# A change to a kernel

A Trainium2 kernel in Tile for eight cores. Each change is traced through the code before it is run; then its result is given, and at the end why.

## The inputs

From the reference program:

~~~python
D_MODEL = 1024
BATCH = 1
SEQ = 512
DEPTH = 2
MIX_WIDTH = D_MODEL
A_HEADS = 6
A_QK_DIM = 32
A_V_DIM = 2 * A_QK_DIM
A_WIDTH = A_HEADS * A_V_DIM
POOL_WINDOWS = (2, 4, 8, 16)
POOL_GROUP_DIM = 64
POOL_GROUPS = len(POOL_WINDOWS)
POOL_WIDTH = POOL_GROUPS * POOL_GROUP_DIM
C_HEADS = 6
C_KV_GROUPS = 2
C_HEADS_PER_GROUP = C_HEADS // C_KV_GROUPS
C_HEAD_DIM = 64
C_WIDTH = C_HEADS * C_HEAD_DIM
C_KV_WIDTH = C_KV_GROUPS * C_HEAD_DIM
CMP_BLOCK = 32
CMP_STRIDE = 16
SEL_BLOCK = 64
N_SEL = 16
WINDOW = 512
N_BRANCH = 3
FORCED_SCORE = 1.0e4
D_FF = 4 * D_MODEL
ROPE_THETA = 10000.0
LN_EPS = 1e-5
RMS_EPS = 1e-6
ALPHA = (2 * DEPTH) ** 0.25
BETA = (8 * DEPTH) ** -0.25
Q_BLOCK = 128
NSA_Q_BLOCK = 64
N_IN = sum(IN_SPLITS)
kernel_name = "hymba_diffattn_pool_nsa_deepnorm"
_drawn_inputs = setup_float32
def setup_float32(seed: int = 0) -> dict:
    key = jax.random.key(0)
    ks = jax.random.split(key, 22)
    def nrm(k, shape, s):
        return jax.random.normal(k, shape, jnp.float32) * s
    return {
        'x': nrm(ks[0], (BATCH, SEQ, D_MODEL), 1.0),
        'w_in': nrm(ks[1], (DEPTH, D_MODEL, N_IN), D_MODEL ** -0.5),
        'lam_q1': nrm(ks[2], (DEPTH, A_QK_DIM), 0.1),
        'lam_k1': nrm(ks[3], (DEPTH, A_QK_DIM), 0.1),
        'lam_q2': nrm(ks[4], (DEPTH, A_QK_DIM), 0.1),
        'lam_k2': nrm(ks[5], (DEPTH, A_QK_DIM), 0.1),
        'subln_g': 1.0 + nrm(ks[6], (DEPTH, A_V_DIM), 0.02),
        'w_pool': nrm(ks[7], (DEPTH, POOL_GROUPS, POOL_GROUP_DIM, POOL_GROUP_DIM), POOL_GROUP_DIM ** -0.5),
        'pool_scale': 1.0 + nrm(ks[8], (DEPTH, POOL_WIDTH), 0.1),
        'cmp_pe_k': nrm(ks[9], (DEPTH, CMP_BLOCK, C_HEAD_DIM), 0.1),
        'cmp_pe_v': nrm(ks[10], (DEPTH, CMP_BLOCK, C_HEAD_DIM), 0.1),
        'w_cmp_k': nrm(ks[11], (DEPTH, CMP_BLOCK, C_HEAD_DIM, C_HEAD_DIM), (CMP_BLOCK * C_HEAD_DIM) ** -0.5),
        'w_cmp_v': nrm(ks[12], (DEPTH, CMP_BLOCK, C_HEAD_DIM, C_HEAD_DIM), (CMP_BLOCK * C_HEAD_DIM) ** -0.5),
        'w_out': nrm(ks[13], (DEPTH, MIX_WIDTH, D_MODEL), BETA * MIX_WIDTH ** -0.5),
        'ln1_g': 1.0 + nrm(ks[14], (DEPTH, D_MODEL), 0.02),
        'ln1_b': nrm(ks[15], (DEPTH, D_MODEL), 0.02),
        'w_up': nrm(ks[16], (DEPTH, D_MODEL, D_FF), D_MODEL ** -0.5),
        'w_down': nrm(ks[17], (DEPTH, D_FF, D_MODEL), BETA * D_FF ** -0.5),
        'ln2_g': 1.0 + nrm(ks[18], (DEPTH, D_MODEL), 0.02),
        'ln2_b': nrm(ks[19], (DEPTH, D_MODEL), 0.02),
    }
def setup_float32(seed=0):
    import zlib
    import numpy as np
    out = dict(_drawn_inputs(seed))
    spreads = {}
    factors = {'lam_q1': 2.785,
     'lam_k1': 3.65,
     'lam_q2': 4.552,
     'subln_g': 8.0,
     'pool_scale': 2.735,
     'cmp_pe_k': 8.0,
     'cmp_pe_v': 3.469}
    for name, (base, spread) in spreads.items():
        noise = np.random.default_rng([zlib.crc32(name.encode()), seed]).standard_normal(out[name].shape)
        drawn = base * np.exp(spread * noise) if base else spread * noise
        out[name] = __import__('jax').numpy.asarray(drawn.astype(out[name].dtype))
    for name, factor in factors.items():
        out[name] = (out[name] * factor).astype(out[name].dtype)
    return out
def setup_inputs():
    return {k: jnp.asarray(v).astype(jnp.bfloat16) for k, v in setup_float32(0).items()}
~~~

## The kernel

This version passes the check below.

~~~python
import math
import ml_dtypes
import numpy as np
from concourse import mybir
import concourse.bass as bass
BF = mybir.dt.bfloat16
F32 = mybir.dt.float32
AF = mybir.ActivationFunctionType
OP = mybir.AluOpType
AX = mybir.AxisListType
T = 512
D = 1024
DEPTH = 2
ALPHA = (2 * DEPTH) ** 0.25
LN_EPS = 1e-5
RMS_EPS = 1e-6
NEG = -1e30
BIG = 3.0e38
GROUPS = [list(range(8))]
def input_shard_spec():
    eight = ("core_a", "core_b", "hbm")
    return {
        "w_up": (None, None, eight),
        "w_down": (None, eight, None),
    }
class InOrder:
    def __init__(self, tc, eng):
        self._tc, self._eng = tc, eng
    def __getattr__(self, name):
        fn = getattr(self._eng, name)
        def call(*a, **k):
            ins = fn(*a, **k)
            self._tc.keep_in_program_order(ins)
            return ins
        return call
class Packer:
    def __init__(self):
        self.parts, self.off, self.w = [], {}, 0
    def add(self, name, arr):
        arr = np.asarray(arr, np.float32)
        arr = arr.reshape(arr.shape[0], arr.shape[1], -1) if arr.ndim > 2 else arr
        self.off[name] = (self.w, arr.shape[-1])
        self.parts.append(arr)
        self.w += arr.shape[-1]
    def array(self):
        return np.concatenate(self.parts, axis=-1)
def per_core_tables():
    pk = Packer()
    c = np.arange(8)[:, None, None]
    i = (np.arange(128) % 64)[None, :, None]
    tq = 8 * i + c
    low = (np.arange(128) < 64)[None, :, None]
    def tab(dim):
        inv = 1.0 / (10000.0 ** (np.arange(0, dim, 2, dtype=np.float64) / dim))
        ang = tq * inv[None, None, :]
        return np.cos(ang), np.sin(ang)
    ca, sa = tab(32)
    cc, sc = tab(64)
    cos = np.where(low, np.concatenate([ca] * 4, -1), np.concatenate([cc] * 2, -1))
    sin = np.where(low, np.concatenate([-sa, sa, -sa, sa], -1), np.concatenate([-sc, sc], -1))
    qs = np.where(low, 32.0 ** -0.5, 64.0 ** -0.5)
    pk.add("cosk", cos)
    pk.add("sink", sin)
    pk.add("cosq", cos * qs)
    pk.add("sinq", sin * qs)
    r = np.arange(8)[:, None]
    def mask(tqq, n):
        tk = (8 * np.arange(n)[None, :] + r).reshape(1, 1, 8 * n)
        return np.where(tk <= tqq, 0.0, NEG)
    q32 = (np.arange(128) % 32)[None, :, None]
    pk.add("mLo", mask(8 * q32 + c, 32))
    pk.add("mHi", mask(8 * (q32 + 32) + c, 64))
    pk.add("mC", mask(tq, 64))
    n = np.arange(32)[None, None, :]
    okc = (16 * n + 31 <= tq) & (n < 31)
    pk.add("mCmp", np.where(okc, 0.0, NEG))
    pk.add("okr", (tq >= 31).astype(np.float32))
    p = np.arange(128)
    pr, pj = p // 16, p % 16
    M = np.zeros((8, 128, 4, 4, 64), np.float32)
    inv = np.zeros((8, 128, 2, 64), np.float32)
    q = np.arange(64)
    for cc_ in range(8):
        tqq = 8 * q + cc_
        for g, w in enumerate((2, 4, 8, 16)):
            cnt = np.minimum(tqq + 1, w)
            for kt in range(4):
                tkk = 8 * (16 * kt + pj) + pr
                inw = (tkk[:, None] <= tqq[None, :]) & (tkk[:, None] > tqq[None, :] - w)
                M[cc_, :, kt, g, :] = inw - cnt[None, :] * (tkk[:, None] == tqq[None, :])
            inv[cc_, (g % 2) * 64:(g % 2) * 64 + 64, g // 2, :] = 1.0 / cnt[None, :]
    pk.add("M", M.reshape(8, 128, -1))
    return pk.array().astype(ml_dtypes.bfloat16), pk.off, inv.reshape(8, 128, 128)
def const_tables():
    pk = Packer()
    p = np.arange(128)
    pk.add("ident", np.eye(128, dtype=np.float32))
    pk.add("mA", (p[:, None] // 32 == np.arange(4)[None, :]).astype(np.float32))
    hh, qq = p // 64, p % 32
    col = np.arange(64)
    pk.add("eyeA", ((hh[:, None] == col[None, :] // 32) & (qq[:, None] == col[None, :] % 32)).astype(np.float32))
    pk.add("bones", (p[:, None] // 64 == p[None, :] // 64).astype(np.float32) / 64.0)
    tt, aa = np.arange(64) // 16, np.arange(64) % 16
    sel = (p[:, None, None] % 16 == aa[None, None, :]) & (tt[None, None, :] == np.arange(4)[None, :, None])
    pk.add("sel", sel.astype(np.float32).reshape(128, 256))
    pair = (p[:, None] % 64 == p[None, :] % 64).astype(np.float32) / 1024.0
    return pk.array().astype(ml_dtypes.bfloat16), pk.off, pair
def kernel(tc, ins, outs):
    nc = tc.nc
    out = outs[0]
    V, A, G, PE, SP = (InOrder(tc, e) for e in (nc.vector, nc.scalar, nc.gpsimd, nc.tensor, nc.sync))
    pcb, pco, invt = per_core_tables()
    cb, co, pairt = const_tables()
    pc_d = nc.inline_tensor(pcb, name="pc_tab")
    inv_d = nc.inline_tensor(np.ascontiguousarray(invt, np.float32), name="inv_tab")
    cb_d = nc.inline_tensor(cb, name="const_tab")
    pair_d = nc.inline_tensor(np.ascontiguousarray(pairt, np.float32), name="pair_tab")
    nc.scalar.preload_act_table_set("natural_log_exp_and_others")
    pid = nc.sync.partition_id()
    with tc.sbuf_pool(name="sb", bufs=1) as sb, tc.sbuf_pool(name="wk", bufs=1) as wk, \
            tc.psum_pool(name="ps", bufs=1) as psp:
        cnt = [0]
        def S(shape, dt=BF, name=None):
            return sb.tile(shape, dt, name=name)
        BUFS = {"hr": 2, "xT": 2, "zb": 2, "Pt": 7, "PTC": 4, "PTA": 3, "Dg": 5, "rq": 4, "sm": 4, "rcp": 4}
        def W(shape, dt=BF, tag="w"):
            cnt[0] += 1
            return wk.tile(shape, dt, name=f"{tag}{cnt[0]}", tag=tag, bufs=BUFS.get(tag, 1))
        def P(nm, tag="S", dt=F32):
            cnt[0] += 1
            return psp.tile([128, 512 if dt == F32 else 1024], dt, name=f"P{nm}_{cnt[0]}", tag=f"b{tag}", bufs={"S": 3, "T": 3, "O": 2}[tag])
        xb = S([128, 512], name="xb")
        xv = ins["x"][0].rearrange("(i r) (n c) -> r n i c", r=8, n=2)
        for n in range(2):
            SP.dma_start(out=xb[64 * n:64 * n + 64, :], in_=xv[bass.ds(pid, 1), n].rearrange("o i c -> (o i) c"))
        ct = S([128, cb.shape[1]], name="ct")
        A.dma_start(out=ct[:], in_=cb_d[:, :])
        wT0 = S([128, 2, 8, 160], name="wT0")
        for h in range(2):
            v = ins["w_in"][0][:, 1280 * h:1280 * h + 1280].rearrange("(k p) (s c) -> s p k c", p=128, s=8)
            SP.dma_start(out=wT0[:, h], in_=v[bass.ds(pid, 1)].rearrange("o p k c -> (o p) k c"))
        wg = S([128, 2, 8, 18], name="wg")
        for l in range(DEPTH):
            A.dma_start(out=wg[:, l], in_=ins["w_in"][l].rearrange("(k p) c -> p k c", p=128)[:, :, 2560:2578])
        pct = S([128, pcb.shape[2]], name="pct")
        def C(name):
            o, w = co[name]
            return ct[:, o:o + w]
        def PC(name):
            o, w = pco[name]
            return pct[:, o:o + w]
        ident = C("ident")
        lamt = S([128, 4, 2, 32], name="lamt")
        prow = S([16, 64], name="prow")
        qrow = S([16, 128], name="qrow")
        wc = S([128, 2, 2, 4, 64], name="wc")
        invc = S([128, 2, 64], F32, name="invc")
        pairM = S([128, 128], F32, name="pairM")
        wpool = S([128, 2, 2, 64], name="wp")
        lamp = S([128, 2, 2, 32], F32, name="lamp")
        lamc = S([128, 2], F32, name="lamc")
        G.memset(qrow[:], 0.0)
        def small_loads():
            gated(pct[0:1, 0:1], pct[:], pc_d[bass.ds(pid, 1)].rearrange("o p f -> (o p) f"), xT[0:1, 0, 0:1])
            for kv, (pn, wn) in enumerate((("cmp_pe_k", "w_cmp_k"), ("cmp_pe_v", "w_cmp_v"))):
                wsrc = ins[wn][:, :, :, :].rearrange("l (a c) d e -> c d (l a) e", c=8)
                psrc = ins[pn][:, :, :].rearrange("l (a c) d -> c (l a) d", c=8)
                SP.dma_start(out=wc[0:64, kv].rearrange("p l a e -> p (l a) e"), in_=wsrc[bass.ds(pid, 1)].rearrange("o d a e -> (o d) a e"))
                SP.dma_start(out=prow[8 * kv:8 * kv + 8, :], in_=psrc[bass.ds(pid, 1)].rearrange("o a d -> (o a) d"))
            for kv in range(2):
                G.tensor_copy(wc[64:128, kv].rearrange("p l a e -> p (l a e)"), wc[0:64, kv].rearrange("p l a e -> p (l a e)"))
        def more_loads():
            SP.dma_start(out=qrow[0:2, 0:64], in_=ins["subln_g"][:, :])
            SP.dma_start(out=qrow[2:6, :], in_=ins["pool_scale"][:, :].rearrange("l (a p) -> (l a) p", p=128))
            for k, nm in enumerate(("lam_q1", "lam_k1", "lam_q2", "lam_k2")):
                SP.dma_start(out=lamt[:, k].rearrange("p a b -> p (a b)"), in_=ins[nm][:, :].flatten().partition_broadcast(128))
            for l in range(DEPTH):
                for gp in range(2):
                    SP.dma_start(out=wpool[64 * gp:64 * gp + 64, l], in_=ins["w_pool"][l].rearrange("(a g) c d -> g c a d", g=2)[gp])
            SP.dma_start(out=pairM[:], in_=pair_d[:, :])
            SP.dma_start(out=invc[:].rearrange("p a b -> p (a b)"), in_=inv_d[bass.ds(pid, 1)].rearrange("o p f -> (o p) f"))
        wout = [S([128, 8, 1024], name="wout")] * 2
        wup = [S([128, 8, 512], name="wup")] * 2
        wdn = [S([128, 4, 1024], name="wdn")] * 2
        lnp = S([128, 2, 4, 512], name="lnp")
        w1 = {nm: S([128, 2, 8, n], name=f"win{nm}") for nm, n in (("a", 512), ("b", 384), ("c", 384))}
        def gated(cell, o_ap, i_ap, gate):
            G.tensor_copy(cell, gate)
            SP.dma_start(out=o_ap, in_=i_ap)
        def load_wout(l, gate, part=None):
            w = ins["w_out"][l]
            for k0, k1 in (((0, 2),), ((2, 5),), ((0, 2), (2, 5)))[2 if part is None else part]:
                gated(wout[l][0:1, k0, 0:1], wout[l][:, k0:k1, :], w[128 * k0:128 * k1, :].rearrange("(k p) c -> p k c", p=128), gate)
            for g in range(0 if part == 0 else 2):
                r0 = 640 + 192 * g
                gated(wout[l][64 * g:64 * g + 1, 5, 0:1], wout[l][64 * g:64 * g + 64, 5:8, :], w[r0:r0 + 192, :].rearrange("(j e) c -> e j c", e=64), gate)
        def load_ffn(l, gate, which=("up", "down")):
            for kk in range(2 if "up" in which else 0):
                gated(wup[l][0:1, 4 * kk, 0:1], wup[l][:, 4 * kk:4 * kk + 4], ins["w_up"][l].rearrange("(k p) c -> p k c", p=128)[:, 4 * kk:4 * kk + 4], gate)
            for kk in range(2 if "down" in which else 0):
                gated(wdn[l][0:1, 2 * kk, 0:1], wdn[l][:, 2 * kk:2 * kk + 2], ins["w_down"][l].rearrange("(k p) c -> p k c", p=128)[:, 2 * kk:2 * kk + 2], gate)
        def load_ln(l):
            for k, nm in enumerate(("ln1_g", "ln1_b", "ln2_g", "ln2_b")):
                v = ins[nm][l].rearrange("(n c) -> n c", n=2)
                for n in range(2):
                    SP.dma_start(out=lnp[64 * n:64 * n + 64, l, k, :], in_=v[n].partition_broadcast(64))
        def load_win1(nm, gate, hs=(0, 1)):
            src = ins["w_in"][1].rearrange("(k p) c -> p k c", p=128)
            pieces = {"a": ((0, 0, 384, 896), (1, 0, 2048, 2560)), "b": ((0, 0, 0, 384), (1, 0, 1408, 1792)),
                      "c": ((0, 0, 896, 1280), (1, 0, 1280, 1408), (1, 128, 1792, 2048))}[nm]
            for h, o, a, b in pieces:
                if h not in hs:
                    continue
                gated(w1[nm][0:1, h, 0, o:o + 1], w1[nm][:, h, :, o:o + b - a], src[:, :, a:b], gate)
        VS = [S([128, 512], name=f"VS{l}") for l in range(DEPTH)]
        t1k = S([128, 384], name="t1k")
        t2k = S([128, 384], name="t2k")
        qC = S([128, 3, 2, 64], name="qC")
        kcp = S([128, 2, 32], F32, name="kcp")
        epsl = S([128, 2], F32, name="epsl")
        V.memset(epsl[:, 0:1], LN_EPS)
        V.memset(epsl[:, 1:2], RMS_EPS)
        G.memset(t1k[64:128, 256:384], 0.0)
        G.memset(t2k[64:128, 256:384], 0.0)
        G.memset(qC[:], 0.0)
        G.memset(kcp[:], 0.0)
        PJ = S([128, 8, 160], name="PJ")
        KT = S([128, 8, 5, 64], name="KT")
        VL = S([128, 4, 512], name="VL")
        VH = S([128, 4, 384], name="VH")
        KC = S([128, 8, 64], F32, name="KC")
        XA = S([128, 8, 8, 64], name="XA")
        RC = [S([128, 4, 512], name=f"RC{n}") for n in range(2)]
        FIN = XA[:].rearrange("p r k i -> p r (k i)")
        shared = [t[:] for t in (PJ, KT, VL, VH, KC, XA, *RC)]
        def transpose_x(zb, dst):
            pt = P("pt", "T", BF)
            for j in range(4):
                PE.transpose(pt[:, 128 * j:128 * j + 128], zb[:, 128 * j:128 * j + 128], ident)
            V.tensor_copy(dst[:].rearrange("p (n j) i -> p j n i", n=2), pt[:, 0:512].rearrange("p (j n i) -> p j n i", j=4, n=2))
        def keep_warm(n, src, tag="T"):
            wb = P("wb", tag)
            for _ in range(n):
                PE.matmul(wb[:], lhsT=src[:, 0:128], rhs=src, start=True, stop=True)
        def flat(t):
            return t[:].rearrange("p k i -> p (k i)")
        xres = xb
        xT = W([128, 8, 64], tag="xT")
        transpose_x(xb, xT)
        def rope_mul(src, lo, hd, cos, sin, t1, t2, e1, e2):
            b, n = src.shape[1], src.shape[2]
            h2 = hd // 2
            def v4(ap, h):
                return ap.rearrange("p b (h e) -> p b h e", e=h)
            e1.tensor_tensor(v4(t1, 64), v4(src, 64), cos[lo:lo + 64, 0:64].unsqueeze(1).unsqueeze(1).to_broadcast([64, b, n // 64, 64]), OP.mult)
            s5 = src.rearrange("p b (h t e) -> p b h t e", t=2, e=h2)
            d5 = t2.rearrange("p b (h t e) -> p b h t e", t=2, e=h2)
            for t in range(2):
                sb_ = sin[lo:lo + 64, t * h2:(t + 1) * h2].unsqueeze(1).unsqueeze(1).to_broadcast([64, b, n // hd, h2])
                e2.tensor_tensor(d5[:, :, :, t, :], s5[:, :, :, 1 - t, :], sb_, OP.mult)
        def layernorm(acc, res, l, which):
            g, b = lnp[:, l, 2 * which, :], lnp[:, l, 2 * which + 1, :]
            t = W([128, 512], F32, tag="lnt")
            st = W([128, 2, 2], F32, tag="lnst")
            jk = W([128, 512], BF, tag="lnjk")
            for h in range(2):
                c = slice(256 * h, 256 * h + 256)
                V.scalar_tensor_tensor(t[:, c], res[:, c], ALPHA, acc[:, c], OP.mult, OP.add, accum_out=st[:, h, 0:1])
                A.activation(jk[:, c], t[:, c], AF.Square, accum_out=st[:, h, 1:2])
            pm = P("pm", "T")
            for h in range(2):
                PE.matmul(pm[:, 0:2], lhsT=pairM[:], rhs=st[:, h, :], start=(h == 0), stop=(h == 1))
            keep_warm(5, jk[:])
            ms = W([128, 1], F32, tag="lnms")
            V.tensor_copy(ms[:], pm[:, 0:1])
            nv = W([128, 1], F32, tag="lnnv")
            V.scalar_tensor_tensor(nv[:], ms[:], ms[:], pm[:, 1:2], OP.mult, OP.subtract)
            rs = W([128, 1], F32, tag="lnrs")
            A.activation(rs[:], nv[:], AF.Ln, scale=-1.0, bias=epsl[:, 0:1])
            A.activation(rs[:], rs[:], AF.Exp, scale=-0.5)
            y = W([128, 512], BF, tag="lny")
            V.scalar_tensor_tensor(y[:], t[:], ms[:], g, OP.subtract, OP.mult)
            y2 = W([128, 512], BF, tag="lny2")
            zb = W([128, 512], BF, tag="zb")
            ca, cb_ = slice(0, 256), slice(256, 512)
            A.activation(y2[:, cb_], y[:, cb_], AF.Copy, scale=rs[:])
            V.scalar_tensor_tensor(zb[:, ca], y[:, ca], rs[:], b[:, ca], OP.mult, OP.add)
            V.tensor_tensor(zb[:, cb_], y2[:, cb_], b[:, cb_], OP.add)
            return zb
        with tc.collective(replica_groups=GROUPS, shared_outs=shared, sems=24) as cc:
            sem = iter(cc.sems)
            def send(*parts):
                s = next(sem)
                inc, dsts = 0, []
                for dst, src, pat in parts:
                    inc += cc.remote_dma_broadcast_einops(dst, src, remote_sem=s, **pat)
                    dsts.append(dst)
                cc.wait_inc(s, inc, acquire=dsts)
            def gather_x():
                for n in range(2):
                    send((XA[:, :, 4 * n:4 * n + 4, :], xT[:, 4 * n:4 * n + 4, :], dict(repeat="R p k i -> S p R k i")))
            gather_x()
            keep_warm(8, flat(xT))
            small_loads()
            load_wout(0, xT[0:1, 0, 0:1], 0)
            more_loads()
            def gate_matmul(l):
                pg = P("pg", "T")
                for k in range(8):
                    for g in range(2):
                        PE.matmul(pg[64 * g:64 * g + 64, 0:9], lhsT=xT[:, k, :], rhs=wg[:, l, k, 9 * g:9 * g + 9], start=(k == 0), stop=(k == 7))
                ge = W([128, 9], F32, tag="ge")
                V.tensor_scalar(ge[:], pg[:, 0:9], -1.0, 80.0, OP.mult, OP.min)
                A.activation(ge[:], ge[:], AF.Exp)
                V.tensor_scalar(ge[:], ge[:], 1.0, None, OP.add)
                gates = W([128, 3, 3], F32, tag="gates")
                V.reciprocal(gates[:].rearrange("p j r -> p (j r)"), ge[:])
                V.tensor_tensor(gates[:, :, 0], gates[:, :, 0], PC("okr").to_broadcast([128, 3]), OP.mult)
                return gates
            pjs = W([128, 8, 160], tag="pjs")
            pjb = [P("pj") for _ in range(3)]
            for n in range(2):
                for r in range(8):
                    b, o = r // 3, 160 * (r % 3)
                    for k in range(4 * n, 4 * n + 4):
                        for h in range(2):
                            PE.matmul(pjb[b][64 * h:64 * h + 64, o:o + 160], lhsT=XA[:, r, k, :], rhs=wT0[:, h, k, :],
                                      start=(r % 3 == 0 and k == 0), stop=(r in (2, 5, 7) and k == 7))
                    if n == 1 and r in (2, 5, 7):
                        dst = pjs[:, 3 * b:r + 1, :].rearrange("p r c -> p (r c)")
                        (A.copy if b != 1 else V.tensor_copy)(dst, pjb[b][:, 0:160 * (r % 3 + 1)])
            send((PJ[:], pjs[:], dict(rearrange="R p S f -> S p R f")))
            gates = gate_matmul(0)
            ptp = P("ptp", "T", BF)
            PE.transpose(ptp[0:64, 0:16], prow[:], ident[0:16, 0:16])
            prT = S([128, 16], name="prT")
            for h in range(2):
                V.tensor_copy(prT[64 * h:64 * h + 64, :], ptp[0:64, 0:16])
            pec = S([128, 4], F32, name="pec")
            pk0 = P("pk0", "T")
            for g in range(2):
                r = slice(64 * g, 64 * g + 64)
                for c4 in range(4):
                    kv, l = c4 // 2, c4 % 2
                    for a in range(4):
                        col = 8 * kv + 4 * l + a
                        PE.matmul(pk0[r, c4:c4 + 1], lhsT=wc[r, kv, l, a, :], rhs=prT[r, col:col + 1], start=(c4 == 0 and a == 0), stop=(c4 == 3 and a == 3))
            V.tensor_copy(pec[:], pk0[:, 0:4])
            gcol = S([128, 2], F32, name="gcol")
            pscol = S([128, 2, 2], F32, name="pscol")
            def lambdas():
                for k in range(2):
                    G.tensor_tensor(lamp[:, k], lamt[:, 2 * k], lamt[:, 2 * k + 1], OP.mult)
                lams = S([128, 2, 2], F32, name="lams")
                V.tensor_reduce(lams[:], lamp[:], AX.X, OP.add)
                lame = S([128, 2, 2], F32, name="lame")
                A.activation(lame[:].rearrange("p a b -> p (a b)"), lams[:].rearrange("p a b -> p (a b)"), AF.Exp)
                V.tensor_tensor(lamc[:], lame[:, 1, :], lame[:, 0, :], OP.subtract)
                for l in range(DEPTH):
                    li = 0.8 - 0.6 * math.exp(-0.3 * l)
                    V.tensor_scalar(lamc[:, l:l + 1], lamc[:, l:l + 1], -li, None, OP.add)
                V.memset(lamc[0:32, :], 1.0)
                V.memset(lamc[64:96, :], 1.0)
                ptq2 = P("ptq2", "T", BF)
                PE.transpose(ptq2[:, 0:16], qrow[:], ident[0:16, 0:16])
                V.tensor_copy(pscol[:].rearrange("p l a -> p (l a)"), ptq2[:, 2:6])
                for l in range(DEPTH):
                    li = 0.8 - 0.6 * math.exp(-0.3 * l)
                    for h in range(2):
                        V.tensor_scalar(gcol[64 * h:64 * h + 64, l:l + 1], ptq2[0:64, l:l + 1], 1.0 - li, None, OP.mult)
            for l in range(DEPTH):
                def keys(ka, ksw):
                    rope_mul(ka, 0, 32, PC("cosk"), PC("sink"), t1k[0:64, 0:384].unsqueeze(1), t2k[0:64, 0:384].unsqueeze(1), V, V)
                    rope_mul(ksw, 64, 64, PC("cosk"), PC("sink"), t1k[64:128, 0:256].rearrange("p (a e) -> p a e", a=2),
                             t2k[64:128, 0:256].rearrange("p (a e) -> p a e", a=2), V, V)
                def keys_t():
                    ptk = P("ptk", "T")
                    for t in range(3):
                        for i, tt in enumerate((t1k, t2k)):
                            PE.matmul(ptk[:, 128 * t:128 * t + 128], lhsT=tt[:, 128 * t:128 * t + 128], rhs=ident, start=(t == 0 and i == 0), stop=(t == 2 and i == 1))
                    KTs = W([128, 5, 64], tag="KTs")
                    V.tensor_copy(KTs[:].rearrange("p a b -> p (a b)"), ptk[:, 0:320])
                    send((KT[:], KTs[:], dict(repeat="R p a b -> S p R a b")))
                t1q = W([128, 384], tag="t1q")
                t2q = W([128, 384], tag="t2q")
                qcp = W([128, 384], tag="qcp")
                def queries(qa, qc):
                    rope_mul(qa, 0, 32, PC("cosq"), PC("sinq"), t1q[0:64, :].unsqueeze(1), t2q[0:64, :].unsqueeze(1), V, V)
                    rope_mul(qc.unsqueeze(1), 64, 64, PC("cosq"), PC("sinq"), t1q[64:128, :].unsqueeze(1), t2q[64:128, :].unsqueeze(1), G, V)
                qA = W([128, 3, 2, 4, 32], tag="qA")
                def queries_t():
                    ptq = P("ptq", "T")
                    for t in range(3):
                        for i, tt in enumerate((t1q, t2q)):
                            PE.matmul(ptq[:, 128 * t:128 * t + 128], lhsT=tt[:, 128 * t:128 * t + 128], rhs=ident, start=(t == 0 and i == 0), stop=(t == 2 and i == 1))
                    q4 = ptq[:, 0:384].rearrange("p (t s q) -> p t s q", t=3, s=2)
                    for t in range(3):
                        V.tensor_tensor(qA[:, t], q4[:, t, 0, :].rearrange("p (h q) -> p h q", h=2).unsqueeze(2).to_broadcast([128, 2, 4, 32]),
                                        C("mA").unsqueeze(1).unsqueeze(3).to_broadcast([128, 2, 4, 32]), OP.mult)
                    return q4
                def queries_c(q4):
                    for g in range(2):
                        r = slice(64 * g, 64 * g + 64)
                        A.copy(qC[r, :, g, :], q4[r, :, 1, :])
                def compressed(kcm, vcm):
                    c1 = W([128, 128], tag="c1")
                    c2 = W([128, 128], tag="c2")
                    rope_mul(kcm.unsqueeze(1), 64, 64, PC("cosk"), PC("sink"), c1[64:128, :].unsqueeze(1), c2[64:128, :].unsqueeze(1), G, V)
                    return c1, c2, vcm
                def compressed_t(c1, c2, vcm):
                    ptc = P("ptc", "T")
                    i64 = ident[64:128, 64:128]
                    PE.matmul(ptc[:, 64:128], lhsT=vcm, rhs=i64, start=True, stop=False)
                    PE.matmul(ptc[:, 0:64], lhsT=c1[64:128, :], rhs=i64, start=False, stop=False)
                    PE.matmul(ptc[:, 0:64], lhsT=c2[64:128, :], rhs=i64, start=False, stop=True)
                    kvT = W([128, 2, 64], tag="kvT")
                    A.copy(kvT[:].rearrange("p a b -> p (a b)"), ptc[:, 0:128])
                    return kvT
                def compressed_m(kvT):
                    pkc = P("pkc", "T")
                    for g in range(2):
                        lo = 64 * g
                        for kv in range(2):
                            kv2 = kvT[lo:lo + 64, kv, :].rearrange("p (n t) -> p t n", t=2)
                            for a in range(4):
                                PE.matmul(pkc[lo:lo + 64, 32 * kv:32 * kv + 31], lhsT=wc[lo:lo + 64, kv, l, a, :], rhs=kv2[:, a % 2, a // 2:a // 2 + 31],
                                          start=(kv == 0 and a == 0), stop=(kv == 1 and a == 3))
                    for kv in range(2):
                        V.tensor_scalar(kcp[:, kv, 0:31], pkc[:, 32 * kv:32 * kv + 31], pec[:, 2 * kv + l:2 * kv + l + 1], None, OP.add)
                    send((KC[:], kcp[:].rearrange("p a b -> p (a b)"), dict(repeat="R p f -> S p R f")))
                vpat = dict(repeat="R (k j) c -> S (R j) k c", sizes={"j": 16})
                VSl = VS[l]
                if l == 0:
                    PJf = PJ[:].rearrange("p r c -> p (r c)")
                    keys(PJf[0:64, 384:768].unsqueeze(1), PJf[64:128, 768:1280].rearrange("p (a w) -> p a w", a=2)[:, :, 0:128])
                    keys_t()
                    A.copy(qcp[64:128, :].rearrange("p (j g e) -> p g j e", g=2, j=3), PJf[64:128, 128:512].rearrange("p (g j e) -> p g j e", g=2, j=3))
                    queries(PJf[0:64, 0:384].unsqueeze(1), qcp[64:128, :])
                    A.copy(VSl[64:128, 0:256].rearrange("p (a w) -> p a w", a=2), PJf[64:128, 768:1280].rearrange("p (a w) -> p a w", a=2)[:, :, 128:256])
                    A.copy(VSl[64:128, 256:384], PJf[64:128, 0:128])
                    send((VL[:], PJf[0:64, 768:1280], vpat), (VH[:], VSl[64:128, 0:384], vpat))
                    cargs = compressed(PJf[64:128, 512:640], PJf[64:128, 640:768])
                    q4 = queries_t()
                    kvT = compressed_t(*cargs)
                    queries_c(q4)
                    lambdas()
                else:
                    def proj(nm, ks, ps):
                        n = w1[nm].shape[3]
                        for k in ks:
                            for h in range(2):
                                w = w1[nm][:, h, k, :]
                                if nm == "b" and h == 1:
                                    w = w.rearrange("p (g j e) -> p j g e", g=2, j=3)
                                PE.matmul(ps[64 * h:64 * h + 64, 0:n], lhsT=xT[:, k, :], rhs=w, start=(k == 0), stop=(k == 7))
                    pa, pb_, pc_ = P("pa"), P("pb"), P("pc")
                    proj("a", range(8), pa)
                    sa = W([128, 384], tag="sa")
                    A.copy(sa[:, 0:384], pa[:, 0:384])
                    A.copy(VSl[0:64, 0:128], pa[0:64, 384:512])
                    A.copy(VSl[64:128, 128:256], pa[64:128, 384:512])
                    keys(sa[0:64, :].unsqueeze(1), sa[64:128, :].rearrange("p (a w) -> p a w", a=3)[:, 0:3:2, :])
                    proj("b", range(6), pb_)
                    keys_t()
                    proj("b", range(6, 8), pb_)
                    sq_ = W([128, 384], tag="sqv")
                    A.copy(sq_[:], pb_[:, 0:384])
                    queries(sq_[0:64, :].unsqueeze(1), sq_[64:128, :])
                    proj("c", range(8), pc_)
                    gates = gate_matmul(1)
                    scv = W([128, 256], tag="scv")
                    A.copy(scv[64:128, :], pc_[64:128, 128:384])
                    A.copy(VSl[64:128, 256:384], pc_[64:128, 0:128])
                    A.copy(VSl[0:64, 128:512], pc_[0:64, 0:384])
                    q4 = queries_t()
                    cargs = compressed(scv[64:128, 0:128], scv[64:128, 128:256])
                    G.tensor_copy(VSl[64:128, 0:128], sa[64:128, 128:256])
                    send((VL[:], VSl[0:64, :], vpat), (VH[:], VSl[64:128, 0:384], vpat))
                    kvT = compressed_t(*cargs)
                    queries_c(q4)
                keep_warm(2, ct[:, 0:512], "O")
                compressed_m(kvT)
                if l == 1:
                    load_wout(1, kcp[0:1, 0, 0:1], 1)
                    load_ln(1)
                if l == 0:
                    load_wout(0, kcp[0:1, 0, 0:1], 1)
                    load_ln(0)
                    load_ffn(0, kcp[0:1, 0, 0:1], ("up",))
                    load_win1("a", kcp[0:1, 0, 0:1])
                    load_win1("b", kcp[0:1, 0, 0:1], (0,))
                eyeL = W([128, 64], tag="eyeL")
                oA, oC = P("oA", "O"), P("oC", "O")
                tiles = [("A", t, h) for t in range(3) for h in range(2)] + [("C", br, j) for br in range(2) for j in range(3)]
                st = {}
                PTA = {t: W([128, 4, 2, 64], tag="PTA") for t in range(3)}
                OFF = (0, 128, 224, 288)
                def scale_masks():
                    G.tensor_scalar(eyeL[:], C("eyeA"), lamc[:, l:l + 1], 1.0, OP.mult, OP.mult)
                def stage_s(i):
                    kind, x, y = tiles[i]
                    ps = P("s")
                    if kind == "A":
                        nk, lt, kt_i, mask = (32, 64)[y], qA[:, x, y].rearrange("p u q -> p (u q)"), 2 * x, PC(("mLo", "mHi")[y])
                    else:
                        nk, lt, kt_i, mask = 64, qC[:, y].rearrange("p g q -> p (g q)"), 1 + 2 * x, PC("mC")
                    sv = ps[:, 0:8 * nk]
                    PE.matmul(sv, lhsT=lt, rhs=KT[:, :, kt_i, 0:nk], start=True, stop=True)
                    st[i] = (sv, nk, mask)
                def stage_e(i):
                    sv, nk, mask = st[i]
                    nm = W([128, 1], F32, tag="rq")
                    V.tensor_tensor_reduce(out=sv, in0=sv, in1=mask, scale=-1.0, scalar=BIG, op0=OP.add, op1=OP.min, accum_out=nm[:])
                    Pt = W([128, 4, 8, 16], tag="Pt")
                    sm = W([128, 1], F32, tag="sm")
                    A.activation(Pt[:, 0:nk // 16].rearrange("p k r a -> p r k a"), sv.rearrange("p (r k a) -> p r k a", r=8, a=16), AF.Exp, scale=-1.0, bias=nm[:], accum_out=sm[:])
                    st[i] = (Pt, sm)
                def stage_d(i):
                    kind, x, y = tiles[i]
                    Pt, sm = st[i]
                    rg = W([128, 1], F32, tag="rcp")
                    V.reciprocal(rg[:], sm[:])
                    Dg = W([128, 128], tag="Dg")
                    if kind == "A":
                        G.tensor_scalar(Dg[:, 0:64], eyeL[:], rg[:], 1.0, OP.mult, OP.mult)
                    else:
                        (V if i >= 10 else G).tensor_scalar(Dg[:], ident, rg[:], gates[:, y, 1 + x:2 + x], OP.mult, OP.mult)
                    st[i] = (Pt, Dg)
                def stage_t(i):
                    kind, x, y = tiles[i]
                    Pt, Dg = st[i]
                    pt = P("t", "T")
                    if kind == "A":
                        nkt = 2 + 2 * y
                        for kt in range(nkt):
                            PE.matmul(pt[:, 64 * kt:64 * kt + 64], lhsT=Pt[:, kt].rearrange("p r a -> p (r a)"), rhs=Dg[:, 0:64], start=(kt == 0), stop=(kt == nkt - 1))
                        (V.tensor_copy if y == 0 else A.copy)(PTA[x][:, 0:nkt, :, 32 * y:32 * y + 32], pt[:, 0:64 * nkt].rearrange("p (k h q) -> p k h q", h=2, q=32))
                    else:
                        d3 = Dg[:].rearrange("p (g q) -> p g q", g=2)
                        for kt in range(4):
                            n = 64 - 16 * kt
                            PE.matmul(pt[:, OFF[kt]:OFF[kt] + 2 * n].rearrange("p (g q) -> p g q", g=2), lhsT=Pt[:, kt].rearrange("p r a -> p (r a)"),
                                      rhs=d3[:, :, 16 * kt:64], start=(kt == 0), stop=(kt == 3))
                        PTC = W([128, 320], tag="PTC")
                        (V.tensor_copy if i in (7, 9, 11) else A.copy)(PTC[:], pt[:, 0:320])
                        st[i] = PTC
                def stage_pv(i):
                    kind, x, y = tiles[i]
                    if kind == "A":
                        if y == 0:
                            return
                        for h in range(2):
                            for kt in range(4):
                                lo = 16 * kt
                                PE.matmul(oA[64 * h:64 * h + 64, 64 * x + lo:64 * x + 64], lhsT=VL[:, kt, 64 * (2 * x + h):64 * (2 * x + h) + 64],
                                          rhs=PTA[x][:, kt, h, lo:64], start=(x == 0 and kt == 0), stop=(x == 2 and kt == 3))
                    else:
                        PTC = st[i]
                        for g in range(2):
                            for kt in range(4):
                                n = 64 - 16 * kt
                                PE.matmul(oC[64 * g:64 * g + 64, 64 * y + 16 * kt:64 * y + 64], lhsT=VH[:, kt, 128 * x + 64 * g:128 * x + 64 * g + 64],
                                          rhs=PTC[:, OFF[kt] + g * n:OFF[kt] + g * n + n], start=(i == 6 and kt == 0), stop=(i == 11 and kt == 3))
                mixT = W([128, 8, 64], tag="mixT")
                sq = W([128, 192], tag="sq")
                rst = W([128, 192], F32, tag="rst")
                kcs = W([128, 64], tag="kcs")
                sx = W([128, 3, 32], F32, tag="sx")
                vcT = W([32, 128], tag="vcT")
                ncm = W([128, 3], F32, tag="ncm")
                pce = W([128, 3, 32], tag="pce")
                cs = W([128, 3], F32, tag="cs")
                pcw = W([128, 3, 32], tag="pcw")
                pwT = W([32, 3, 2, 64], tag="pwT")
                yT = W([128, 2, 64], tag="yT")
                bk = {}
                def rms_1():
                    A.activation(sq[:], oA[:, 0:192], AF.Square)
                def rms_2():
                    bk["ms"] = P("pms", "T")
                    PE.matmul(bk["ms"][:, 0:192], lhsT=C("bones"), rhs=sq[:], start=True, stop=True)
                def rms_2b():
                    A.activation(rst[:], bk["ms"][:, 0:192], AF.Ln, bias=epsl[:, 1:2])
                    A.activation(rst[:], rst[:], AF.Exp, scale=-0.5)
                def rms_3():
                    V.scalar_tensor_tensor(mixT[:, 0:3, :].rearrange("p a q -> p (a q)"), oA[:, 0:192], gcol[:, l:l + 1], rst[:], OP.mult, OP.mult)
                k1 = W([128, 4, 64], F32, tag="k1")
                k2 = W([128, 2, 64], F32, tag="k2")
                def cmp_0a():
                    G.tensor_tensor(k1[:], KC[:, 0:4], KC[:, 4:8], OP.add)
                def cmp_0b():
                    G.tensor_tensor(k2[:], k1[:, 0:2], k1[:, 2:4], OP.add)
                    G.tensor_tensor(kcs[:], k2[:, 0], k2[:, 1], OP.add)
                def cmp_1():
                    bk["sc"], bk["vc"] = P("psc", "T"), P("pvc", "T")
                    for j in range(3):
                        PE.matmul(bk["sc"][:, 32 * j:32 * j + 32], lhsT=qC[:, j].rearrange("p g q -> p (g q)"), rhs=kcs[:, 0:32], start=(j == 0), stop=(j == 2))
                    PE.matmul(bk["vc"][0:32, 0:128], lhsT=kcs[:, 32:64], rhs=ident, start=True, stop=True)
                def cmp_2():
                    V.tensor_tensor(sx[:], bk["sc"][:, 0:96].rearrange("p (j n) -> p j n", j=3), PC("mCmp").unsqueeze(1).to_broadcast([128, 3, 32]), OP.add)
                    V.tensor_reduce(ncm[:], sx[:], AX.X, OP.max, negate=True)
                    A.copy(vcT[:], bk["vc"][0:32, 0:128])
                def cmp_3():
                    G.tensor_tensor(sx[:], sx[:], ncm[:].unsqueeze(2).to_broadcast([128, 3, 32]), OP.add)
                def cmp_4():
                    A.activation(pce[:].rearrange("p j n -> p (j n)"), sx[:].rearrange("p j n -> p (j n)"), AF.Exp)
                def cmp_5():
                    V.tensor_reduce(cs[:], pce[:], AX.X, OP.add)
                    V.reciprocal(cs[:], cs[:])
                    G.tensor_tensor(cs[:], cs[:], gates[:, :, 0], OP.mult)
                    G.tensor_tensor(pcw[:], pce[:], cs[:].unsqueeze(2).to_broadcast([128, 3, 32]), OP.mult)
                def cmp_6():
                    bk["tw"] = P("ptw", "T")
                    for j in range(3):
                        PE.matmul(bk["tw"][0:32, 128 * j:128 * j + 128], lhsT=pcw[:, j, :], rhs=ident, start=(j == 0), stop=(j == 2))
                def cmp_7():
                    V.tensor_copy(pwT[:].rearrange("p j g q -> p (j g q)"), bk["tw"][0:32, 0:384])
                def cmp_8():
                    for g in range(2):
                        PE.matmul(oC[64 * g:64 * g + 64, 0:192], lhsT=vcT[:, 64 * g:64 * g + 64], rhs=pwT[:, :, g, :], start=False, stop=False)
                def pool_1():
                    bk["py"] = py = P("py", "T")
                    for gp in range(2):
                        for pr, (Vx, off) in enumerate(((VL, 384), (VH, 256))):
                            g = 2 * pr + gp
                            for kt in range(4):
                                PE.matmul(py[64 * gp:64 * gp + 64, 64 * pr:64 * pr + 64], lhsT=Vx[:, kt, off + 64 * gp:off + 64 * gp + 64],
                                          rhs=PC("M").rearrange("p (k g q) -> p k g q", k=4, g=4)[:, kt, g, :], start=(pr == 0 and kt == 0), stop=(pr == 1 and kt == 3))
                def pool_2():
                    V.tensor_tensor(yT[:], bk["py"][:, 0:128].rearrange("p (a q) -> p a q", a=2), invc[:], OP.mult)
                def pool_3():
                    bk["pb"] = pb = P("pb", "T")
                    for gp in range(2):
                        for pr in range(2):
                            r = slice(64 * gp, 64 * gp + 64)
                            PE.matmul(pb[r, 64 * pr:64 * pr + 64], lhsT=wpool[r, l, pr, :], rhs=yT[r, pr, :], start=(pr == 0), stop=(pr == 1))
                def pool_4():
                    for pr in range(2):
                        A.activation(mixT[:, 3 + pr, :], bk["pb"][:, 64 * pr:64 * pr + 64], AF.Copy, scale=pscol[:, l, pr:pr + 1])
                def out_proj(ks):
                    for k in ks:
                        for n in range(2):
                            PE.matmul(po[64 * n:64 * n + 64, :], lhsT=mixT[:, k, :], rhs=wout[l][:, k, 512 * n:512 * n + 512], start=(k == 3), stop=(k == 7))
                qf = qA[:].rearrange("p t h u q -> p (t h u q)")
                extra = {0: (scale_masks,), 3: (cmp_0a,), 4: (cmp_0b,), 5: (pool_1,), 6: (pool_2, cmp_1), 7: (cmp_2, cmp_3), 8: (cmp_4, pool_3),
                         9: (pool_4, cmp_5), 10: (cmp_6,)}
                stage_s(0)
                for i in range(12):
                    if i + 1 < 12:
                        stage_s(i + 1)
                    stage_e(i)
                    if i >= 2:
                        stage_d(i - 2)
                    if i >= 4:
                        stage_t(i - 4)
                    if i >= 6:
                        stage_pv(i - 6)
                    if i < 4:
                        keep_warm(2 if i % 2 else 1, ct[:, 0:512])
                    if i in (7, 8, 9):
                        PE.matmul(oA[:, 192:448], lhsT=qf[:, 0:128], rhs=qf[:, 0:256], start=False, stop=False)
                    for fn in extra.get(i, ()):
                        fn()
                rms_1()
                stage_d(10)
                stage_t(8)
                stage_pv(6)
                stage_d(11)
                rms_2()
                stage_t(9)
                stage_pv(7)
                stage_t(10)
                cmp_7()
                stage_pv(8)
                stage_t(11)
                rms_2b()
                cmp_8()
                stage_pv(9)
                po = P("po", "S")
                out_proj((3, 4))
                stage_pv(10)
                stage_pv(11)
                rms_3()
                out_proj((0, 1, 2))
                A.copy(mixT[:, 5:8, :].rearrange("p a q -> p (a q)"), oC[:, 0:192])
                out_proj(range(5, 8))
                keep_warm(3, flat(mixT))
                zb = layernorm(po[:], xres, l, 0)
                xres = zb
                xT = W([128, 8, 64], tag="xT")
                transpose_x(zb, xT)
                gather_x()
                keep_warm(6, flat(xT))
                if l == 0:
                    load_ffn(0, xT[0:1, 0, 0:1], ("down",))
                    load_win1("b", xT[0:1, 0, 0:1], (1,))
                    load_win1("c", xT[0:1, 0, 0:1])
                    load_wout(1, xT[0:1, 0, 0:1], 0)
                hid = W([128, 4, 512], tag="hid")
                def r3(ap):
                    return ap.rearrange("p (r t a) -> p r t a", t=4, r=8)
                ub = [P("up", "S"), P("up", "S"), P("up", "S"), P("up", "T")]
                for f in range(4):
                    for k in range(4):
                        PE.matmul(ub[f][:], lhsT=wup[l][:, k, 128 * f:128 * f + 128], rhs=XA[:, :, k, :], start=(k == 0), stop=False)
                for f in range(4):
                    for k in range(4, 8):
                        PE.matmul(ub[f][:], lhsT=wup[l][:, k, 128 * f:128 * f + 128], rhs=XA[:, :, k, :], start=False, stop=(k == 7))
                    hr = W([128, 512], F32, tag="hr")
                    A.activation(hr[:], ub[f][:], AF.Relu)
                    V.tensor_tensor(hid[:, f, :].rearrange("p (t r a) -> p r t a", t=4, r=8), r3(hr[:]), r3(ub[f][:]), OP.mult)
                parts = [W([128, 4, 512], tag=f"part{n}") for n in range(2)]
                d0 = [P("d0", "T"), P("d0", "T"), P("d0", "O"), P("d0", "O")]
                for f in range(4):
                    for t in range(4):
                        PE.matmul(d0[t][:], lhsT=hid[:, f, 128 * t:128 * t + 128], rhs=wdn[l][:, f, 0:512], start=(f == 0), stop=(f == 3))
                for t in range(4):
                    (V.tensor_copy if t % 2 == 0 else A.copy)(parts[0][:, t, :], d0[t][:])
                rpat = dict(rearrange="R (S a) t c -> S (R a) t c")
                send((RC[0][:], parts[0][:], rpat))
                for t in range(4):
                    ps = P("d1")
                    for f in range(4):
                        PE.matmul(ps[:], lhsT=hid[:, f, 128 * t:128 * t + 128], rhs=wdn[l][:, f, 512:1024], start=(f == 0), stop=(f == 3))
                    (V.tensor_copy if t % 2 == 0 else A.copy)(parts[1][:, t, :], ps[:])
                    if t % 2 == 1:
                        send((RC[1][:, t - 1:t + 1], parts[1][:, t - 1:t + 1], rpat))
                if l == 0:
                    load_ffn(1, parts[1][0:1, 3, 0:1])
                pr_ = P("pr", "O")
                sel = C("sel").rearrange("p (t i) -> p t i", t=4)
                for n in range(2):
                    for t in range(4):
                        PE.matmul(pr_[64 * n:64 * n + 64, :], lhsT=sel[:, t, :], rhs=RC[n][:, t, :], start=(t == 0), stop=(t == 3))
                keep_warm(3, RC[1][:, 3, :])
                zb = layernorm(pr_[:], xres, l, 1)
                if l + 1 < DEPTH:
                    xres = zb
                    xT = W([128, 8, 64], tag="xT")
                    transpose_x(zb, xT)
                else:
                    for h in range(2):
                        send((FIN[:, :, 256 * h:256 * h + 256], zb[:, 256 * h:256 * h + 256], dict(repeat="R p f -> S p R f")))
        ov = out[0].rearrange("(i r) (n c) -> n i r c", r=8, n=2)
        for h in range(2):
            c = slice(256 * h, 256 * h + 256)
            SP.dma_start(out=ov[0][:, :, c], in_=FIN[0:64, :, c])
            nc.scalar.dma_start(out=ov[1][:, :, c], in_=FIN[64:128, :, c])
~~~

## The check

Each version is built for the chip and then run in the instruction-level simulator with its race detector on. The run must end, and the outputs must be finite and agree with the reference within bounds. A version can fail by a data race, a semaphore race, a deadlock, NaN or inf, wrong values, a read of memory that it has not written, or a refusal by the build. The simulator fills memory that was never written with NaN and refuses most reads of bytes that still belong to an earlier tile. Tile gives a tile its slot at its first write; tiles of one tag take their slots in the order in which the code first writes them, while other ready work may be reordered; a deadlock over slots is found when the kernel is built.

## Change 1, to the kernel above

~~~diff
--- before.py
+++ after.py
@@ -542,7 +542,7 @@
                             PE.matmul(pt[:, OFF[kt]:OFF[kt] + 2 * n].rearrange("p (g q) -> p g q", g=2), lhsT=Pt[:, kt].rearrange("p r a -> p (r a)"),
                                       rhs=d3[:, :, 16 * kt:64], start=(kt == 0), stop=(kt == 3))
                         PTC = W([128, 320], tag="PTC")
-                        (V.tensor_copy if i in (7, 9, 11) else A.copy)(PTC[:], pt[:, 0:320])
+                        (V.tensor_copy if i in (7, 8, 10) else A.copy)(PTC[:], pt[:, 0:320])
                         st[i] = PTC
                 def stage_pv(i):
                     kind, x, y = tiles[i]
@@ -575,9 +575,9 @@
                 yT = W([128, 2, 64], tag="yT")
                 bk = {}
                 def rms_1():
-                    A.activation(sq[:], oA[:, 0:192], AF.Square)
+                    V.tensor_tensor(sq[:], oA[:, 0:192], oA[:, 0:192], OP.mult)
                 def rms_2():
-                    bk["ms"] = P("pms", "T")
+                    bk["ms"] = P("pms")
                     PE.matmul(bk["ms"][:, 0:192], lhsT=C("bones"), rhs=sq[:], start=True, stop=True)
                 def rms_2b():
                     A.activation(rst[:], bk["ms"][:, 0:192], AF.Ln, bias=epsl[:, 1:2])
@@ -610,11 +610,11 @@
                     G.tensor_tensor(cs[:], cs[:], gates[:, :, 0], OP.mult)
                     G.tensor_tensor(pcw[:], pce[:], cs[:].unsqueeze(2).to_broadcast([128, 3, 32]), OP.mult)
                 def cmp_6():
-                    bk["tw"] = P("ptw", "T")
+                    bk["tw"] = P("ptw")
                     for j in range(3):
                         PE.matmul(bk["tw"][0:32, 128 * j:128 * j + 128], lhsT=pcw[:, j, :], rhs=ident, start=(j == 0), stop=(j == 2))
                 def cmp_7():
-                    V.tensor_copy(pwT[:].rearrange("p j g q -> p (j g q)"), bk["tw"][0:32, 0:384])
+                    A.copy(pwT[:].rearrange("p j g q -> p (j g q)"), bk["tw"][0:32, 0:384])
                 def cmp_8():
                     for g in range(2):
                         PE.matmul(oC[64 * g:64 * g + 64, 0:192], lhsT=vcT[:, 64 * g:64 * g + 64], rhs=pwT[:, :, g, :], start=False, stop=False)
@@ -640,10 +640,13 @@
                 def out_proj(ks):
                     for k in ks:
                         for n in range(2):
-                            PE.matmul(po[64 * n:64 * n + 64, :], lhsT=mixT[:, k, :], rhs=wout[l][:, k, 512 * n:512 * n + 512], start=(k == 3), stop=(k == 7))
+                            PE.matmul(po[64 * n:64 * n + 64, :], lhsT=mixT[:, k, :], rhs=wout[l][:, k, 512 * n:512 * n + 512], start=(k == 3), stop=(k == 2))
                 qf = qA[:].rearrange("p t h u q -> p (t h u q)")
                 extra = {0: (scale_masks,), 3: (cmp_0a,), 4: (cmp_0b,), 5: (pool_1,), 6: (pool_2, cmp_1), 7: (cmp_2, cmp_3), 8: (cmp_4, pool_3),
                          9: (pool_4, cmp_5), 10: (cmp_6,)}
+                def spare(bank, n):
+                    for _ in range(n):
+                        PE.matmul(bank[:, 192:448], lhsT=qf[:, 0:128], rhs=qf[:, 0:256], start=False, stop=False)
                 stage_s(0)
                 for i in range(12):
                     if i + 1 < 12:
@@ -658,32 +661,37 @@
                     if i < 4:
                         keep_warm(2 if i % 2 else 1, ct[:, 0:512])
                     if i in (7, 8, 9):
-                        PE.matmul(oA[:, 192:448], lhsT=qf[:, 0:128], rhs=qf[:, 0:256], start=False, stop=False)
+                        spare(oA, 1)
+                    if i in (10, 11):
+                        spare(oA, 2)
                     for fn in extra.get(i, ()):
                         fn()
-                rms_1()
                 stage_d(10)
                 stage_t(8)
                 stage_pv(6)
+                stage_t(9)
+                spare(oC, 2)
                 stage_d(11)
-                rms_2()
-                stage_t(9)
+                stage_t(10)
                 stage_pv(7)
-                stage_t(10)
+                spare(oC, 2)
                 cmp_7()
                 stage_pv(8)
                 stage_t(11)
-                rms_2b()
+                spare(oC, 1)
+                rms_1()
                 cmp_8()
                 stage_pv(9)
+                rms_2()
                 po = P("po", "S")
                 out_proj((3, 4))
                 stage_pv(10)
+                rms_2b()
                 stage_pv(11)
+                V.tensor_copy(mixT[:, 5:8, :].rearrange("p a q -> p (a q)"), oC[:, 0:192])
+                out_proj(range(5, 8))
                 rms_3()
                 out_proj((0, 1, 2))
-                A.copy(mixT[:, 5:8, :].rearrange("p a q -> p (a q)"), oC[:, 0:192])
-                out_proj(range(5, 8))
                 keep_warm(3, flat(mixT))
                 zb = layernorm(po[:], xres, l, 0)
                 xres = zb
~~~

### Trace

1. The diff, in order.
 - PTC evacuation: Vector takes i in (7, 8, 10), ScalarE takes 6, 9, 11.
 - `rms_1`: the square of `oA[:, 0:192]` moves from an activation to `V.tensor_tensor`.
 - `rms_2`: `pms` moves from tag T to tag S.
 - `cmp_6`: `ptw` moves from T to S. `cmp_7`: its copy moves from Vector to ScalarE.
 - `out_proj`: stop moves from k == 7 to k == 2.
 - `spare`: matmuls into columns 192:448, on oA at i = 7..11 and on oC in the tail.
 - The tail: reordered `stage_t`, `stage_pv`, rms and `out_proj` calls; the oC copy moves to Vector.

2. PTC engine choice. `pt[:, 0:320]` is fp32 PSUM and `PTC` is bf16 SBUF; both engines may read PSUM and write SBUF. There is one PSUM source and one destination. The choice of engine changes only which queue does the copy.

3. PTC slots: can the tail block on four buffers? PTC6 is written at i = 10 and PTC7 at i = 11. In the tail `stage_t(8)` writes PTC8, `stage_pv(6)` reads PTC6, and `stage_t(9)` writes PTC9, the fourth. `stage_t(10)` needs a fifth slot and takes that of PTC6, whose reader `stage_pv(6)` stands earlier on the in-order PE. `stage_pv(7)` then frees PTC7 before `stage_t(11)`. No cycle forms.

4. Dg, with five buffers. Dg9 is written at i = 11, Dg10 by `stage_d(10)`, and Dg11 by `stage_d(11)` before its use in `stage_t(11)`. Dg11 reuses the slot of Dg6, last read by `stage_t(6)` at i = 10. `stage_t(10)` follows `stage_d(10)`. These are ordered.

5. Tag S, three banks. The first writes run s9 (at i = 8), s10 (at i = 9), s11 (at i = 10, through `stage_s(i + 1)`), then ptw at the end of i = 10, then pms, then po. The tile ptw takes the bank of s9, released by the exponential of `stage_e(9)`. The tile pms takes that of s10, released by `stage_e(10)`, and po that of s11, released by `stage_e(11)`. All these readers come earlier in program order. The next S tiles are three `up` banks, which need ptw (read by `cmp_7`), pms (read by `rms_2b`) and po (read by the layernorm); all those reads precede them. There are still 3 + 3 + 2 = 8 banks.

6. Tag T now carries fewer tiles: t6 at i = 10, t7 at i = 11, then t8, t9, t10, t11, then the warm bank and `pm`. t9 waits for the copy of t6 and t10 for that of t7, both issued earlier. This closes.

7. `cmp_7` on ScalarE: `bk["tw"][0:32, 0:384]` holds three 128-column products, all written by `cmp_6`, and `pwT` is [32, 384] in flat form. `cmp_8` reads it three calls later, on the PE, and Tile supplies the wait for that dependency. The operand shapes agree.

8. `spare(oA, ...)` at i = 10 and 11. Could it disturb the sums in 0:192? It writes 192:448 with start false, so no written-bits are cleared. At i = 11 it follows `stage_pv(5)`, whose last matmul has stop. By the PSUM page of the Trainium skill, stop has no observable effect. Columns 192:448 are read by nobody. The first oA matmuls, with x = 0 and kt = 0 in each half, came at i = 7, before the first spare. The output is 256 fp32 columns ending at 448, inside the bank of 512.

9. `spare(oC, ...)`. The first one stands after `stage_pv(6)`, where start is true for both g at kt = 0. Both halves have therefore had their bits cleared, and the spare only overwrites or adds in its own columns. `cmp_8`, with start false, adds to 0:192, which `stage_pv(6)`, (7) and (8) have written for y = 0, 1, 2. That is the correct sum of branches, and the copy of oC follows `stage_pv(11)`.

10. `out_proj` order is now 3, 4, then 5, 6, 7, then 0, 1, 2. Start is at k = 3 and stop at k = 2, the true first and last. `mixT[:, 5:8]` is filled by the Vector copy before the second call and `mixT[:, 0:3]` by `rms_3` before the third; `mixT[:, 3:5]` by `pool_4` at i = 9. All eight blocks are written before they are read.

11. `rms_1` in its new form: `V.tensor_tensor(sq[:], oA[:, 0:192], oA[:, 0:192], OP.mult)`. Is each operand legal? `oA` is `P("oA", "O")`, a PSUM tile, and both in0 and in1 are tensor inputs from it. The PSUM page of the Trainium skill allows a VectorE instruction at most one tensor input from PSUM; given two, the chip takes the second as zeros and raises no error. The exceptions are pointer scalars and two match pairs, and `tensor_tensor` with mult is neither. Other Vector lines keep to one: `rms_3` has oA with `rst` in SBUF, the FFN product pairs `hr` in SBUF with `ub`, and `stage_e` pairs `sv` with a mask in SBUF.

12. What follows if it reaches the chip's semantics. `sq` is 0 in all 128 x 192 elements, `pms` is 0, and `rst` = exp(-0.5 ln 1e-6) = 1000. `rms_3` scales oA by 1000 in place of its inverse rms. Everything stays finite, but the A heads swamp the other heads in `po`, and the output is far off. It occurs in both layers, on every schedule.

13. The order of the moved rms calls is otherwise sound: `rms_1` follows the last oA matmul, `rms_2` reads `sq`, `rms_2b` reads `pms`, and `rms_3` follows `rms_2b`.

14. Weighing. Slots, banks, flags and order all close; the single fault is the illegal second PSUM operand in `rms_1`, certain on every schedule. A builder that checks operand rules meets it first and refuses the instruction; without that check the result is finite wrong values. The printed lines do not show which of the two applies. A refusal over the operand is the forecast, with wrong values next.

Verdict before the run: the build refuses it (chance of passing: 14 in 100).

### Result

The version was refused by the build.

~~~text
AssertionError: tensor_tensor: in0 and in1 cannot both be in PSUM; an instruction reads at most one non-scalar input from PSUM (copy one to SBUF first)
~~~

## Trying a fix

Step 11 found it: the message's in0 and in1 are the two `oA[:, 0:192]` operands of `rms_1`. One must come from SBUF; `rst`, float32, [128, 192] and unwritten until `rms_2b`, can hold that copy and keep the square on Vector.

~~~diff
--- before.py
+++ after.py
@@ -576,5 +576,6 @@
                 bk = {}
                 def rms_1():
-                    V.tensor_tensor(sq[:], oA[:, 0:192], oA[:, 0:192], OP.mult)
+                    V.tensor_copy(rst[:], oA[:, 0:192])
+                    V.tensor_tensor(sq[:], oA[:, 0:192], rst[:], OP.mult)
                 def rms_2():
                     bk["ms"] = P("pms")
~~~

The multiply now has one PSUM input and one SBUF input. The float32 copy is exact, and the logarithm overwrites `rst` only after `rms_2` has consumed `sq`, so the reuse adds no cycle and no space. The other Vector lines already keep to one PSUM tensor. The remaining risk is a fault hidden by the refusal, chiefly in the reordered tail or the `spare(oA, 2)` after the last stop. A pass is likely. Chance of passing: 88 in 100.

The patched version stopped with an error in the simulator.

~~~text
concourse.bass_interp.WorkerFailure: Worker process crashed during simulation: 1 (exit code 1), 2 (exit code 1), 3 (exit code 1), 4 (exit code 1), 5 (exit code 1), 6 (exit code 1), 7 (exit code 1)
Worker 1 raised RuntimeError: I-801: start=False matmul into PoA_28_527 outside an open accumulation group in that PSUM bank (none started, already stopped, or the data belongs to another group): missing start=True?
(The other workers' errors are in this exception's `raised`, and on stderr.)
~~~

### A second try, on top of the first

The operand refusal is gone; a second fault that it hid now shows. The message names oA: a matmul with start=False came outside an open accumulation group. At i = 11 `stage_pv(i - 6)` is `stage_pv(5)`, with x = 2 and y = 1. Its kt = 3 matmuls carry stop in both halves and close oA. The added `if i in (10, 11):` then issues `spare(oA, 2)` with start=False on the closed bank. Step 8 excused this by the chip's disregard of stop, but the check follows the group. The spares at 7 to 10 lie inside it, since `stage_pv(4)` returns at once. The i = 11 pair must precede `stage_pv(5)`; moving the block keeps both spares and the true last stop. The oC spares all stand between `stage_pv(6)`, which starts, and `stage_pv(11)`, which stops.

~~~diff
--- before.py
+++ after.py
@@ -658,4 +658,6 @@
                     if i >= 4:
                         stage_t(i - 4)
+                    if i in (10, 11):
+                        spare(oA, 2)
                     if i >= 6:
                         stage_pv(i - 6)
@@ -664,6 +666,4 @@
                     if i in (7, 8, 9):
                         spare(oA, 1)
-                    if i in (10, 11):
-                        spare(oA, 2)
                     for fn in extra.get(i, ()):
                         fn()
~~~

Every oA spare now falls between the starts in `stage_pv(1)` at i = 7 and the stops in `stage_pv(5)` at i = 11, and still writes only columns 192:448. No tile's first write moves, so slots and banks are unchanged. The oC spares and the new k = 3 to k = 2 span of `po` are also inside their groups. A further hidden fault in the tail is the remaining risk, and looks small. Chance of passing: 92 in 100.

The patched version passed the check.

The last run confirms both edits together: one PSUM input in `rms_1`, and oA spares issued before its stops. The run of the first try shows that the build accepts the new `rms_1`; the move was not run alone, nor the patched version on a chip. The patch cures the operand fault; the move satisfies the check. The fix keeps every spare matmul and the square on Vector, and adds one Vector copy out of `oA`. Dropping the pair at i = 11 would also keep the spares inside the group.

## Why change 1 failed

A VectorE instruction may take at most one tensor input from PSUM: the message states the rule, and so does the PSUM page of the Trainium skill. Naming the same bytes twice does not exempt a call. The kernel before the change was safe because `rms_1` was `A.activation(sq[:], oA[:, 0:192], AF.Square)`, with a single tensor input.

The second fault has its own rule: in this kernel the simulator accepts a matmul with start=False only inside an open accumulation group of that PSUM bank. Before the change the extra oA matmuls stood at i = 7, 8 and 9, and the stops came at i = 11, so none followed them. On the chip the PSUM page gives stop no observable effect: the pair at i = 11, with start false and in columns that nothing reads, would leave columns 0:192 alone. There only the checker objects, and the move cures the fault for the check.

On a chip. The build refuses this version, so no program exists and nothing reaches a chip.

The trace in hindsight. The forecast was right. Step 11 decided it: it placed both operands in PSUM and cited the limit. Step 14 is false where it says that the flags close and calls that operand the single fault: the run after the first try stopped on the spares of step 8. That step saw that the spare at i = 11 follows the stop in `stage_pv(5)`, but it weighed this by the chip's rule alone and not by the check's. One count is false: step 7 says that `cmp_8` reads `pwT` three calls after `cmp_7`, but it is the fifth call after it, with `stage_pv(8)`, `stage_t(11)`, `spare(oC, 1)` and `rms_1` between; the conclusion does not depend on it.

Recounted and holding: the tag S order s9, s10, s11, ptw, pms, po over three banks in step 5; the reuse of the slot of PTC6 by PTC10 in step 3 and of Dg6 by Dg11 in step 4; and columns 192:448 inside a bank of 512 in step 8. Step 14 left open whether the builder checks the operand rule; the message settles that it does. The finite values of step 12 were not run. The patched version passed with the slots, banks and tail order of steps 3 to 6, 9, 10 and 13 unchanged.

To carry over. When a square moves from a one-input ScalarE activation to a Vector `tensor_tensor` of a tile with itself, check which memory the tile is in: a PSUM tile named as both in0 and in1 breaks the limit of one PSUM tensor input, and the build refuses it. When filler matmuls with start=False are added, place them inside the open group, after its start and before its stop, even where the chip ignores stop: as in this kernel, the simulator can refuse them outside it.
